# A change to a kernel

A Trainium2 kernel in Tile. Each change is traced through the code before it is run; then its result is given, and at the end why.

## The reference

~~~python
import math
import jax, jax.numpy as jnp
from jax import lax
import numpy as np
D_MODEL = 1024
BATCH = 1
SEQ = 1024
DEPTH = 2
CHUNK = 64
N_A_LAYERS = DEPTH // 2
N_B_LAYERS = DEPTH - N_A_LAYERS
RET_HEADS = 8
RET_QK_DIM = D_MODEL // RET_HEADS
RET_V_DIM = 2 * RET_QK_DIM
RET_QK_WIDTH = RET_HEADS * RET_QK_DIM
RET_WIDTH = RET_HEADS * RET_V_DIM
RET_IN_WIDTH = 2 * RET_QK_WIDTH + 2 * RET_WIDTH
DIFF_HEADS = 8
DIFF_HEAD_DIM = D_MODEL // (2 * DIFF_HEADS)
DIFF_V_DIM = 2 * DIFF_HEAD_DIM
DIFF_QK_WIDTH = DIFF_HEADS * 2 * DIFF_HEAD_DIM
DIFF_WIDTH = DIFF_HEADS * DIFF_V_DIM
DIFF_IN_WIDTH = DIFF_QK_WIDTH + DIFF_WIDTH
KV_WIDTH = DIFF_QK_WIDTH + DIFF_WIDTH
ROPE_THETA = 10000.0
Q_BLOCK = 128
EPS = 1e-6
kernel_name = "yoco_retention_diffattn_sandwich"
def rmsnorm(x, g):
    xf = x.astype(jnp.float32)
    y = xf * lax.rsqrt(jnp.mean(xf * xf, axis=-1, keepdims=True) + EPS)
    return (y * g.astype(jnp.float32)).astype(x.dtype)
def rope(x):
    s, dim = x.shape[1], x.shape[-1]
    half = dim // 2
    inv = ROPE_THETA ** (-jnp.arange(half, dtype=jnp.float32) / half)
    ang = jnp.arange(s, dtype=jnp.float32)[:, None] * inv[None, :]
    shape = (1, s) + (1,) * (x.ndim - 3) + (half,)
    cos = jnp.cos(ang).reshape(shape)
    sin = jnp.sin(ang).reshape(shape)
    xf = x.astype(jnp.float32)
    x1, x2 = xf[..., :half], xf[..., half:]
    return jnp.concatenate([x1 * cos - x2 * sin, x1 * sin + x2 * cos], axis=-1).astype(x.dtype)
def retention(q, k, v):
    b, s, h, dk = q.shape
    dv = v.shape[-1]
    n = s // CHUNK
    log_gamma = jnp.log1p(-jnp.exp2(-5.0 - jnp.arange(h, dtype=jnp.float32)))
    pos = jnp.arange(CHUNK, dtype=jnp.float32)
    diff = pos[:, None] - pos[None, :]
    decay_mask = jnp.where(diff[None] >= 0,
                           jnp.exp(jnp.maximum(diff, 0.0)[None] * log_gamma[:, None, None]),
                           0.0)
    q_decay = jnp.exp((pos[None, :] + 1.0) * log_gamma[:, None])[:, :, None]
    k_decay = jnp.exp((CHUNK - 1.0 - pos[None, :]) * log_gamma[:, None])[:, :, None]
    chunk_decay = jnp.exp(CHUNK * log_gamma)[None, :, None, None]
    def to_chunks(t):
        return t.astype(jnp.float32).reshape(b, n, CHUNK, h, t.shape[-1]).transpose(1, 0, 3, 2, 4)
    qc = to_chunks(q)
    kc = to_chunks(k) * (dk ** -0.5)
    vc = to_chunks(v)
    scores = jnp.einsum('nbhid,nbhjd->nbhij', qc, kc) * decay_mask[None, None]
    intra = jnp.einsum('nbhij,nbhje->nbhie', scores, vc)
    def step(state, inp):
        q_i, k_i, v_i = inp
        inter = jnp.einsum('bhcd,bhde->bhce', q_i * q_decay, state)
        state = state * chunk_decay + jnp.einsum('bhcd,bhce->bhde', k_i * k_decay, v_i)
        return state, inter
    state0 = jnp.zeros((b, h, dk, dv), jnp.float32)
    _, inter = lax.scan(step, state0, (qc, kc, vc))
    o = (intra + inter).transpose(1, 0, 3, 2, 4).reshape(b, s, h, dv)
    mu = jnp.mean(o, axis=-1, keepdims=True)
    var = jnp.mean(jnp.square(o - mu), axis=-1, keepdims=True)
    return (o - mu) * lax.rsqrt(var + EPS)
def diff_attention(q, k, v, lam):
    b, s, h, _, dh = q.shape
    dv = v.shape[-1]
    nblk = s // Q_BLOCK
    scale = dh ** -0.5
    qb = q.reshape(b, nblk, Q_BLOCK, h, 2, dh).transpose(1, 0, 2, 3, 4, 5)
    kf = k.astype(jnp.float32)
    vf = v.astype(jnp.float32)
    key_chunk = jnp.arange(s) // CHUNK
    neg = jnp.finfo(jnp.float32).min
    def block(args):
        q_i, i = args
        q_chunk = (i * Q_BLOCK + jnp.arange(Q_BLOCK)) // CHUNK
        mask = key_chunk[None, :] <= q_chunk[:, None]
        sc = jnp.einsum('bqhtd,bkhtd->bhtqk', q_i.astype(jnp.float32), kf) * scale
        p = jax.nn.softmax(jnp.where(mask, sc, neg), axis=-1)
        w = p[:, :, 0] - lam * p[:, :, 1]
        return jnp.einsum('bhqk,bkhe->bqhe', w, vf)
    out = lax.map(block, (qb, jnp.arange(nblk)))
    return out.transpose(1, 0, 2, 3, 4).reshape(b, s, h, dv)
def setup_inputs(seed: int = 0) -> dict:
    key = jax.random.key(seed)
    ks = jax.random.split(key, 16)
    f32 = jnp.float32
    def nrm(k, shape, scale):
        return jax.random.normal(k, shape, f32) * scale
    return {
        "x": nrm(ks[0], (BATCH, SEQ, D_MODEL), 1.0),
        "pre_norm": 1.0 + nrm(ks[1], (DEPTH, D_MODEL), 0.02),
        "post_norm": 1.0 + nrm(ks[2], (DEPTH, D_MODEL), 0.02),
        "w_in_a": nrm(ks[3], (N_A_LAYERS, D_MODEL, RET_IN_WIDTH), D_MODEL ** -0.5),
        "w_out_a": nrm(ks[4], (N_A_LAYERS, RET_WIDTH, D_MODEL), RET_WIDTH ** -0.5),
        "kv_norm": 1.0 + nrm(ks[5], (D_MODEL,), 0.02),
        "w_kv": nrm(ks[6], (D_MODEL, KV_WIDTH), D_MODEL ** -0.5),
        "w_in_b": nrm(ks[7], (N_B_LAYERS, D_MODEL, DIFF_IN_WIDTH), D_MODEL ** -0.5),
        "lam_q1": nrm(ks[8], (N_B_LAYERS, DIFF_HEAD_DIM), 0.1),
        "lam_k1": nrm(ks[9], (N_B_LAYERS, DIFF_HEAD_DIM), 0.1),
        "lam_q2": nrm(ks[10], (N_B_LAYERS, DIFF_HEAD_DIM), 0.1),
        "lam_k2": nrm(ks[11], (N_B_LAYERS, DIFF_HEAD_DIM), 0.1),
        "sub_norm_b": 1.0 + nrm(ks[12], (N_B_LAYERS, DIFF_V_DIM), 0.02),
        "w_out_b": nrm(ks[13], (N_B_LAYERS, DIFF_WIDTH, D_MODEL), DIFF_WIDTH ** -0.5),
    }
def reference(x, pre_norm, post_norm, w_in_a, w_out_a, kv_norm, w_kv, w_in_b,
              lam_q1, lam_k1, lam_q2, lam_k2, sub_norm_b, w_out_b):
    b, s, _ = x.shape
    k_shared = None
    v_shared = None
    for layer in range(DEPTH):
        h = rmsnorm(x, pre_norm[layer])
        if layer < N_A_LAYERS:
            proj = h @ w_in_a[layer]
            q = proj[..., :RET_QK_WIDTH].reshape(b, s, RET_HEADS, RET_QK_DIM)
            k = proj[..., RET_QK_WIDTH:2 * RET_QK_WIDTH].reshape(b, s, RET_HEADS, RET_QK_DIM)
            v = proj[..., 2 * RET_QK_WIDTH:2 * RET_QK_WIDTH + RET_WIDTH].reshape(b, s, RET_HEADS, RET_V_DIM)
            gate = proj[..., 2 * RET_QK_WIDTH + RET_WIDTH:]
            o = retention(rope(q), rope(k), v).reshape(b, s, RET_WIDTH)
            y = (o.astype(x.dtype) * jax.nn.silu(gate)) @ w_out_a[layer]
        else:
            j = layer - N_A_LAYERS
            if k_shared is None:
                kv = rmsnorm(x, kv_norm) @ w_kv
                k_shared = rope(kv[..., :DIFF_QK_WIDTH].reshape(b, s, DIFF_HEADS, 2, DIFF_HEAD_DIM))
                v_shared = kv[..., DIFF_QK_WIDTH:].reshape(b, s, DIFF_HEADS, DIFF_V_DIM)
            lambda_init = 0.8 - 0.6 * math.exp(-0.3 * layer)
            lam = (jnp.exp(jnp.sum(lam_q1[j].astype(jnp.float32) * lam_k1[j].astype(jnp.float32)))
                   - jnp.exp(jnp.sum(lam_q2[j].astype(jnp.float32) * lam_k2[j].astype(jnp.float32)))
                   + lambda_init)
            proj = h @ w_in_b[layer - N_A_LAYERS]
            q = rope(proj[..., :DIFF_QK_WIDTH].reshape(b, s, DIFF_HEADS, 2, DIFF_HEAD_DIM))
            gate = proj[..., DIFF_QK_WIDTH:]
            o = diff_attention(q, k_shared, v_shared, lam)
            o = rmsnorm(o, sub_norm_b[j]) * (1.0 - lambda_init)
            o = o.reshape(b, s, DIFF_WIDTH).astype(x.dtype)
            y = (o * jax.nn.silu(gate)) @ w_out_b[j]
        x = x + rmsnorm(y, post_norm[layer])
    return x
_drawn_inputs = setup_inputs
def setup_inputs(seed=0):
    import zlib
    import numpy as np
    out = dict(_drawn_inputs(seed))
    spreads = {}
    factors = {'kv_norm': 3.019, 'lam_k1': 8.0, 'lam_q2': 8.0, 'sub_norm_b': 5.363}
    for name, (base, spread) in spreads.items():
        noise = np.random.default_rng([zlib.crc32(name.encode()), seed]).standard_normal(out[name].shape)
        drawn = base * np.exp(spread * noise) if base else spread * noise
        out[name] = __import__('jax').numpy.asarray(drawn.astype(out[name].dtype))
    for name, factor in factors.items():
        out[name] = (out[name] * factor).astype(out[name].dtype)
    return out
~~~

## The kernel

This version passes the check below. Parts that the changes do not touch are left out, as marked.

~~~python
# ... lines 1 to 6 stand in the diff
from concourse import mybir
from concourse._compat import with_exitstack
from concourse.masks import make_identity
F32 = mybir.dt.float32
F32R = mybir.dt.float32r
AF = mybir.ActivationFunctionType
ALU = mybir.AluOpType
AX = mybir.AxisListType
P = 128
D = 1024
S = 1024
NC = S // P
NS = D // P
H = 8
# ... lines 21 to 24 left out
def f32(ap):
    return ap.bitcast(F32)
@with_exitstack
def yoco_kernel(ctx: ExitStack, tc: tile.TileContext, a: dict):
    nc = tc.nc
    const = ctx.enter_context(tc.tile_pool(name="const", bufs=1))
    sb = ctx.enter_context(tc.tile_pool(name="sb", bufs=1))
    dram = ctx.enter_context(tc.tile_pool(name="dram", bufs=1, space=bass.MemoryType.DRAM))
    psum = ctx.enter_context(tc.tile_pool(name="psum", bufs=1, space=bass.MemoryType.PSUM))
    ogd = dram.tile([S, 2 * D], F32, name="ogd")
    y0d = dram.tile([S, D], F32, name="y0d")
    x2d = dram.tile([S, D], F32, name="x2d")
    og2d = dram.tile([S, D], F32, name="og2d")
    qd = dram.tile([H, 4, 64, S], F32, name="qd")
    kd = dram.tile([H, 2, 2, 64, S], F32, name="kd")
# ... lines 40 to 46 stand in the diff
        return sbuf("x", shape, dt, nm)
    def wt(shape, nm, dt=F32R):
        return sbuf("w", shape, dt, nm)
    def wta(shape, nm, dt=F32R):
        return sbuf("wa", shape, dt, nm)
    def st_(shape, nm):
        return sbuf("st", shape, F32, nm)
    def kt(shape, nm, dt=F32):
        return sbuf("k", shape, dt, nm)
    def sm(n):
        return sbuf("m", [P, n], F32, "m")
    PB = {"g": 2, "s2": 2, "s": 2}
    def ps(tag, n=512):
        return psum.tile([P, n], F32, name=f"p{tag}_{next(uid)}", tag=tag, bufs=PB[tag])
    gains = const.tile([P, 25], F32, name="gains")
    g_pre0, g_pre1, g_kv, g_sub = gains[:, 0:8], gains[:, 8:16], gains[:, 16:24], gains[:, 24:25]
    ident = const.tile([P, P], F32, name="ident")
    mhalf = const.tile([P, 4], F32, name="mhalf")
    rstd = const.tile([P, NC], F32, name="rstd")
    avec = const.tile([P, NC, H], F32, name="avec")
    svec = const.tile([P, NC, H], F32, name="svec")
    s2vec = const.tile([P, NC, H], F32, name="s2vec")
    dvs = const.tile([P, 2, H], F32, name="dvs")
    mask = const.tile([P, P], F32, name="mask")
    def split(hi, lo, src, scale=None):
        if scale is None:
            nc.scalar.activation(hi, src, AF.Copy)
            nc.vector.tensor_tensor(out=lo, in0=src, in1=f32(hi), op=ALU.subtract)
        else:
            nc.scalar.activation(hi, src, AF.Copy, scale=scale)
            nc.vector.scalar_tensor_tensor(
                out=lo, in0=src, scalar=scale, in1=f32(hi), op0=ALU.mult, op1=ALU.subtract
            )
    def mm3(out, ops, first=True, last=True):
        n = 3 * len(ops)
        i = 0
        for lh, ll, rh, rl in ops:
            for l, r in ((lh, rh), (lh, rl), (ll, rh)):
                nc.tensor.matmul(out, l, r, start=(first and i == 0), stop=(last and i == n - 1))
                i += 1
    def rsqrt(out, in_, mul, add, n=1):
# ... lines 88 to 94 left out
    def load_x(c, parts=1):
        th, o = c // 4, (c % 4) * P
        n = NS // parts
        st = st_([P, NS, P], "stx")
        for i in range(parts):
            sl = slice(i * n, (i + 1) * n)
            nc.sync.dma_start(st[:, sl], a["xT"][c, :, sl])
            split(xT[th][0][:, sl, o : o + P], xT[th][1][:, sl, o : o + P], st[:, sl])
    def stats_x(c):
        xr = st_([P, D], "xr")
        nc.sync.dma_start(xr, a["x"][c * P : (c + 1) * P, :])
        junk = kt([P, D], "junk")
        ssq = sm(1)
        nc.scalar.activation(junk, xr, AF.Square, accum_out=ssq)
        r = rstd[:, c : c + 1]
        rsqrt(r, ssq, 1.0 / D, EPS)
        nc.vector.tensor_scalar(out=avec[:, c, :], in0=dvs[:, 0, :], scalar1=r, scalar2=r, op0=ALU.mult, op1=ALU.mult)
        nc.vector.tensor_scalar(out=svec[:, c, :], in0=dvs[:, 1, :], scalar1=r, scalar2=None, op0=ALU.mult)
        nc.vector.tensor_tensor(out=s2vec[:, c, :], in0=svec[:, c, :], in1=svec[:, c, :], op=ALU.mult)
    def load_qkv(h, s, tiles):
        w = wt([P, 2, 512], f"wq{h}{s}")
        tiles.append(w)
        st = st_([P, 512], "stw")
        nc.sync.dma_start(st, a["wa"][h, s, :, 0:512])
        split(w[:, 0, :], w[:, 1, :], st, g_pre0[:, s : s + 1])
    def load_gate(h, s, tiles):
        w = wta([P, 2, 2, 256], f"wg{h}{s}")
        st = st_([P, 2, 256], "stg")
        nc.sync.dma_start(st, a["wa"][h, s : s + 2, :, 512:768].rearrange("s p c -> p s c"))
# ... lines 124 to 136 stand in the diff
    load_qkv(0, 0, wq)
    load_qkv(0, 1, wq)
    load_x(1)
    for s in range(2, NS):
        load_qkv(0, s, wq)
    make_identity(nc, ident)
    nc.vector.memset(mhalf, -0.5)
    nc.sync.dma_start(dvs, a["dvs"])
    nc.sync.dma_start(cosA, a["cosA"])
    nc.sync.dma_start(ssinA, a["ssinA"])
    stats_x(0)
    for s in range(0, NS, 2):
        load_gate(0, s, wg)
    nc.sync.dma_start(mask, a["mask"])
    load_x(2)
    stats_x(1)
    w_next = (wq, wg)
    def xs(c, s):
        th, o = c // 4, (c % 4) * P
        return xT[th][0][:, s, o : o + P], xT[th][1][:, s, o : o + P]
    def gemm_qkv(pqs, wq, slabs):
        for s in slabs:
            for c, pq in pqs:
                mm3(pq, [(*xs(c, s), wq[s][:, 0, :], wq[s][:, 1, :])], s == 0, s == NS - 1)
# ... lines 161 to 168 stand in the diff
        u["us"] = r1[:, 512:1024].rearrange("p (a d) -> p a d", a=2)
        u["kk"], u["qq"], u["ss"] = (r2[:, i * 256 : i * 256 + 256].rearrange("p (a d) -> p a d", a=2) for i in range(3))
        q4 = pq[:, 0:256].rearrange("p (f e d) -> p f e d", f=2, e=2)
        o4 = lambda t: t.rearrange("p (e f d) -> p f e d", e=2, f=2)
        cb = cosA[:, c, :].unsqueeze(1).unsqueeze(1).to_broadcast([P, 2, 2, 64])
        snb = ssinA[:, c].unsqueeze(2).to_broadcast([P, 2, 2, 64])
        nc.vector.tensor_tensor(out=o4(t1), in0=q4, in1=cb, op=ALU.mult)
        nc.vector.tensor_tensor(out=o4(t2), in0=q4[:, ::-1], in1=snb, op=ALU.mult)
        nc.gpsimd.tensor_tensor(out=qk, in0=t1, in1=t2, op=ALU.add)
        split(u["v"][:, 0, :], u["v"][:, 1, :], pq[:, 256:512], avec[:, c, u["h"] : u["h"] + 1])
    def gate_and_transpose(u):
        c, qk, qkT = u["c"], u["qk"], u["qkT"]
        pgt = u["pp"][:, 0:256]
        mm3(pgt, [(*xs(c, s), u["wg"][s][:, 0, :], u["wg"][s][:, 1, :]) for s in range(NS)])
        pt = ps("s", 256)
        nc.tensor.transpose(pt[:, 0:P], qk[:, 0:P], ident)
        nc.tensor.transpose(pt[:, P:256], qk[:, P:256], ident)
        nc.scalar.activation(qkT, pt, AF.Copy)
        nc.scalar.activation(u["og"], pgt, AF.Silu, scale=rstd[:, c : c + 1])
        if c < NC - 1:
            kk = u["kk"]
            nc.scalar.activation(kk[:, 0, :], qk[:, P:256], AF.Copy)
# ... lines 191 to 203 left out
    def combine(u):
        h, c = u["h"], u["c"]
        v, us, kk, qq, ss, og = (u[x] for x in ("v", "us", "kk", "qq", "ss", "og"))
# ... lines 207 to 209 left out
        ops = [(ss[:, 0, :], ss[:, 1, :], v[:, 0, :], v[:, 1, :])]
# ... lines 211 to 217 left out
        if c < NC - 1:
            mm3(pk, [(kk[:, 0, :], kk[:, 1, :], v[:, 0, :], v[:, 1, :])])
            Un = sbuf("u", [P, 256], F32, "U")
            if c == 0:
                nc.vector.tensor_copy(Un, pk)
            else:
                nc.vector.scalar_tensor_tensor(out=Un, in0=U, scalar=g128, in1=pk, op0=ALU.mult, op1=ALU.add)
            state["U"] = Un
        st6, mv, r = sm(6), sm(2), sm(1)
        nc.vector.bn_stats(st6, pU)
        nc.vector.bn_aggr(mv, st6)
        rsqrt(r, mv[:, 1:2], s2vec[:, c, h : h + 1], EPS)
        nc.vector.scalar_tensor_tensor(out=og, in0=pU, scalar=mv[:, 0:1], in1=og, op0=ALU.subtract, op1=ALU.mult)
        nc.vector.tensor_scalar(
            out=og, in0=og, scalar1=r, scalar2=svec[:, c, h : h + 1], op0=ALU.mult, op1=ALU.mult
        )
        nc.sync.dma_start(ogd[c * P : (c + 1) * P, h * DV : (h + 1) * DV], og)
    prev = None
    early = [ps("g"), ps("g")]
    gemm_qkv(list(enumerate(early)), w_next[0], range(NS))
    for i in range(H * NC):
# ... lines 239 to 244 stand in the diff
            gemm_qkv([(c, u["pq"])], wq, range(0, NS // 2))
        if prev:
            score(prev)
        if i >= 2:
            gemm_qkv([(c, u["pq"])], wq, range(NS // 2, NS))
        rotate(u)
        if prev:
            combine(prev)
        gate_and_transpose(u)
        prev = u
        if h == 0 and c + 2 < NC:
# ... lines 256 to 263 stand in the diff
        st = st_([P, D], "sto")
        nc.sync.dma_start(st, src[f * P : (f + 1) * P, :])
        split(hi, lo, st, gain)
        return hi, lo
    def transposed(dst_h, dst_l, src):
        for q in range(2):
            pt = ps("s2", 512)
            for j in range(4):
                f = q * 4 + j
                nc.tensor.transpose(pt[:, j * P : (j + 1) * P], src[:, f * P : (f + 1) * P], ident)
            pv = pt.rearrange("p (j q) -> p j q", j=4)
            split(dst_h[:, q * 4 : q * 4 + 4, :], dst_l[:, q * 4 : q * 4 + 4, :], pv)
    def run(steps, lags):
        for i in range(NC + max(lags)):
# ... lines 278 to 295 stand in the diff
        og, oh, ol = T.pop(t)
        y = kt([P, D], "y")
        for hf in range(2):
            py = ps("g")
            cs = slice(hf * 512, hf * 512 + 512)
            mm3(py, [(oh[:, f, :], ol[:, f, :], wo0[f][0][:, cs], wo0[f][1][:, cs]) for f in range(8)])
# ... lines 302 to 315 stand in the diff
            cs = slice(hf * 512, hf * 512 + 512)
            mm3(py, [(oh[:, f, :], ol[:, f, :], wo1[f][0][:, cs], wo1[f][1][:, cs]) for f in range(8)])
            nc.vector.tensor_tensor(out=y[:, cs], in0=py, in1=y[:, cs], op=ALU.add)
        ssq, r = sm(1), sm(1)
        nc.scalar.activation(og, y, AF.Square, accum_out=ssq)
        rsqrt(r, ssq, 1.0 / D, EPS)
        nc.vector.scalar_tensor_tensor(out=y, in0=y, scalar=r, in1=gp0, op0=ALU.mult, op1=ALU.mult)
        nc.vector.tensor_tensor(out=xr, in0=y, in1=xr, op=ALU.add)
        nc.sync.dma_start(x2d[ts_, :], xr)
        ssq2, r2 = sm(1), sm(1)
        nc.scalar.activation(og, xr, AF.Square, accum_out=ssq2)
        rsqrt(r2, ssq2, 1.0 / D, EPS)
        nc.scalar.activation(y, xr, AF.Copy, scale=r2)
        T[t] = y
    def fin1(t):
        th, o = t // 4, (t % 4) * P
        if t % 4 == 0:
            x2T.append([xt([P, NS, 512], f"x2T{th}{hl}") for hl in range(2)])
        transposed(x2T[th][0][:, :, o : o + P], x2T[th][1][:, :, o : o + P], T.pop(t))
    run([lambda t: prep(0, t), gemm0], [0, 1])
    run([lambda t: prep(1, t), gemm1, fin1], [0, 1, 2])
    tabB = const.tile([P, 2 * S], F32, name="tabB", tag="tab")
# ... lines 338 to 415 stand in the diff
        lam = st_([P, 256], "lam")
        nc.sync.dma_start(lam, a["lam"].to_broadcast([P, 256]))
        le = sm(2)
        lp = st_([P, 2, 64], "lp")
        lv = lam.rearrange("p (a b d) -> p a b d", a=2, b=2)
        nc.vector.tensor_tensor(out=lp, in0=lv[:, :, 0, :], in1=lv[:, :, 1, :], op=ALU.mult)
        nc.vector.tensor_reduce(out=le, in_=lp, axis=AX.X, op=ALU.add)
        nc.scalar.activation(le, le, AF.Exp)
# ... lines 424 to 430 stand in the diff
        nt = 512 * (th + 1)
        q = wta([P, 2, 512], "q")
        nc.sync.dma_start(f32(q), qd[h, :, :, tk].rearrange("(t s) d k -> (s d) t k", t=2))
        if th == 0:
            kh = wta([P, 2, 512], "kh")
            kht = [kh[:, 0], kh[:, 1]]
            src = kd[h, 0, :, :, 0:nt].rearrange("t d k -> d t k")
            nc.sync.dma_start(f32(kh)[0:64], src)
            nc.sync.dma_start(f32(kh)[64:128], src)
            kv = wta([P, 2, 512], "kv")
            kl, v = kv[:, 0], f32(kv)[:, 1].rearrange("p (c e) -> p c e", c=4)
        else:
            kht = [wta([P, S], "kh"), wta([P, S], "kh")]
            for t in range(2):
                nc.sync.dma_start(f32(kht[t])[0:64], kd[h, 0, t])
                nc.sync.dma_start(f32(kht[t])[64:128], kd[h, 0, t])
            kl = wta([P, S], "kl")
# ... lines 448 to 465 stand in the diff
            cs = slice(c0, min(nk, c0 + 512))
            nc.tensor.matmul(sc[:, cs], q[:, t, qs], kht[t][:, cs], start=True, stop=False)
            nc.tensor.matmul(sc[:, cs], q[rows, t, qs], kl[rows, cs], start=False, stop=True)
        nc.vector.memset(sc[0:64, nk - 64 : nk], NEG)
        nc.vector.tensor_reduce(out=nm[:, t : t + 1], in_=sc[:, :nk], axis=AX.X, op=ALU.max, negate=True)
        pr = u["P"][t][:, :nk]
        nc.scalar.activation(pr, sc[:, :nk], AF.Exp, bias=nm[:, t : t + 1], accum_out=s_[:, t : t + 1])
        if t == 1:
            rc, cf, w = u["rc"], u["cf"], u["P"][0][:, :nk]
            nc.vector.reciprocal(rc, s_)
            nc.vector.tensor_scalar(
                out=cf, in0=s_[:, 0:1], scalar1=rc[:, 1:2], scalar2=nlam, op0=ALU.mult, op1=ALU.mult
# ... lines 478 to 485 stand in the diff
        pt = ps("s")
        for k in range(k0, k1, P):
# ... lines 488 to 518 stand in the diff
        heads = {}
        def fetch(k):
            if k < len(blocks) and blocks[k][:2] not in heads:
                h, th = blocks[k][:2]
                if (th, h // 2) not in projected:
                    return False
                heads[h, th] = load_head(h, th)
            return True
        for k in range(len(blocks) + 2):
            while not fetch(k):
                yield None
            fetch(k + 2)
            c_ = None
            if k < len(blocks):
                h, th, j = blocks[k]
                c_ = {"n": k, "h": h, "th": th, "j": j, "nk": (th * 4 + j + 1) * P, "hd": heads[h, th]}
            if c_:
                scores(c_, 0)
                yield 0.11 * (c_["nk"] // P)
            if a_:
                values(a_)
                yield 0.22 * (a_["nk"] // P)
            if c_:
                scores(c_, 1)
                yield 0.11 * (c_["nk"] // P)
            if b_:
                turn(b_, 0)
                yield 0.44
                if b_["nk"] > 512:
                    turn(b_, 1)
# ... lines 549 to 574 stand in the diff
                f = q * 4 + j
                nc.tensor.transpose(pt[:, j * P : (j + 1) * P], og[:, f * P : (f + 1) * P], ident)
            pv = pt.rearrange("p (j q) -> p j q", j=4)
            split(oh[:, q * 4 : q * 4 + 4, :], ol[:, q * 4 : q * 4 + 4, :], pv)
        T[t] = oh, ol
    def out_gemm(t):
        ts_ = slice(t * P, (t + 1) * P)
        oh, ol = T.pop(t)
        y = kt([P, D], "y")
        xr = st_([P, D], "xr")
# ... lines 585 to 601 stand in the diff
            cs = slice(hf * 512, hf * 512 + 512)
# ... lines 603 to 643 stand in the diff
    tok = np.arange(S, dtype=f)
    def table(half):
        inv = np.power(f(10000.0), -np.arange(half, dtype=f) / f(half))
        ang = tok[:, None] * inv[None, :]
        return np.cos(ang), np.sin(ang)
    c, s = table(64)
    cosA = np.ascontiguousarray(c.reshape(NC, P, 64).transpose(1, 0, 2))
    s = s.reshape(NC, P, 64).transpose(1, 0, 2)
    ssinA = np.ascontiguousarray(np.stack([-s, s], axis=2))
    c, s = table(32)
    cosB = np.ascontiguousarray(np.tile(c.T, (4, 1)))
    sinB = np.ascontiguousarray(np.tile(s.T, (4, 1)))
    lg = np.log1p(-np.exp2(-5.0 - np.arange(H)))
# ... lines 657 to 659 left out
    return {
        "cosA": cosA.astype(f),
        "ssinA": ssinA.astype(f),
        "cosB": cosB.astype(f),
        "sinB": sinB.astype(f),
# ... lines 665 to 667 left out
def _layout(i):
# ... lines 669 to 676 left out
    wa = np.concatenate([qk.reshape(D, H, 256), v, g], axis=2)
    wa = wa.reshape(NS, P, H, 768).transpose(2, 0, 1, 3)
# ... lines 679 to 683 left out
    wb = np.stack([np.concatenate([rot(m[:, :1024]), m[:, 1024:].reshape(D, 4, 256)], axis=2) for m in (wi, wkv)])
    wb = wb.reshape(2, NS, P, 4, 512).transpose(0, 3, 1, 2, 4)
# ... lines 686 to 715 left out
~~~

## The check

Each version is built for the chip and then run in the instruction-level simulator with its race detector on. The run must end, and the outputs must be finite and agree with the reference within bounds. A version can fail by a data race, a semaphore race, a deadlock, NaN or inf, wrong values, a read of memory that it has not written, or a refusal by the build. The simulator fills memory that was never written with NaN and refuses most reads of bytes that still belong to an earlier tile. Tile gives a tile its slot at its first write; tiles of one tag take their slots in the order in which the code first writes them, while other ready work may be reordered; a deadlock over slots is found when the kernel is built. The race detector takes semaphore waits and drains, with what follows from them, as order. Queue order serves between TensorE's matmuls and transposes, except in the row-tile case below; on another engine it does not order a compute instruction's write after an earlier compute instruction's read, whatever the distance. It also counts as data races, when nothing orders them, two engines on one PSUM bank and 32-partition quadrant, reads included; two matmuls from different row tiles of one tiling mode into one bank and quadrant; and two Pool instructions in which different Q7 cores both read or both write the same 16 partitions, the cores being counted from each operand's start partition. A wait on an engine's compute instruction covers its earlier compute instructions. Most reads of SBUF or PSUM bytes last written under another tensor's name are refused, padding included.

## Change 1, to the kernel above

~~~diff
--- before.py
+++ after.py
@@ -1,6 +1,5 @@
 import math
 from contextlib import ExitStack
-from itertools import islice
 import numpy as np
 import concourse.bass as bass
 import concourse.tile as tile
@@ -40,7 +39,7 @@
     vd = dram.tile([S, D], F32, name="vd")
     gd = dram.tile([S, D], F32, name="gd")
     uid = iter(range(1 << 30))
-    BUFS = {"x": 4, "w": 12, "wa": 8, "st": 5, "k": 6, "m": 48, "u": 2}
+    BUFS = {"x": 4, "w": 10, "wa": 8, "st": 4, "k": 4, "p0": 2, "p1": 1, "wT": 2, "ob": 2, "m": 48, "u": 2}
     def sbuf(tag, shape, dt, nm):
         return sb.tile(shape, dt, name=f"{nm}_{next(uid)}", tag=tag, bufs=BUFS[tag])
     def xt(shape, nm, dt=F32R):
@@ -124,13 +123,15 @@
         for i in range(2):
             split(w[:, i, 0], w[:, i, 1], st[:, i], g_pre0[:, s + i : s + i + 1])
             tiles.append(w[:, i])
-    def load_wa(h):
-        wq, wg = [], []
-        for s in range(NS):
-            load_qkv(h, s, wq)
-            if s % 2 == 1:
-                load_gate(h, s - 1, wg)
-        return wq, wg
+    def load_step(h, c, wq, wg):
+        free = BUFS["w"] - NS
+        if 1 <= c <= free:
+            load_qkv(h, c - 1, wq)
+        if 1 <= c <= 4:
+            load_gate(h, 2 * c - 2, wg)
+        if c == NC - 1:
+            for s in range(free, NS):
+                load_qkv(h, s, wq)
     nc.sync.dma_start(gains, a["gains"])
     load_x(0, parts=2)
     wq, wg = [], []
@@ -161,8 +162,8 @@
     def rotate(u):
         c = u["c"]
         pq, pp, wg = u["pq"], u["pp"], u["wg"]
-        a1 = kt([P, 1024], "a1")
-        r1, r2 = kt([P, 1024], "r1", F32R), kt([P, 768], "r2", F32R)
+        a1 = sbuf("p0", [P, 1024], F32, "a1")
+        r1, r2 = sbuf("wT", [P, 1024], F32R, "r1"), kt([P, 768], "r2", F32R)
         t1, t2, qk, og = (a1[:, i * 256 : i * 256 + 256] for i in range(4))
         u.update(qk=qk, qkT=t1, sc=t2[:, 0:P], og=og)
         u["v"] = r1[:, 0:512].rearrange("p (a d) -> p a d", a=2)
@@ -239,6 +240,7 @@
         h, c = divmod(i, NC)
         if c == 0:
             wq, wg = w_next
+            w_next = ([], [])
         u = {"h": h, "c": c, "wg": wg, "pp": ps("s2", 1024)}
         u["pq"] = early[i] if i < 2 else ps("g")
         if i >= 2:
@@ -256,8 +258,8 @@
             if c + 3 < NC:
                 load_x(c + 3)
             stats_x(c + 2)
-        if c == (1 if h else 5) and h + 1 < H:
-            w_next = load_wa(h + 1)
+        if h + 1 < H:
+            load_step(h + 1, c, *w_next)
     score(prev)
     combine(prev)
     def load_wo(src, f, gain, hi, lo):
@@ -278,18 +280,18 @@
             for f, lag in zip(steps, lags):
                 if 0 <= i - lag < NC:
                     f(i - lag)
-    gp0 = const.tile([P, D], F32, name="gp0", tag="gp")
+    gp0 = sbuf("p1", [P, D], F32, "gp0")
     nc.sync.dma_start(gp0, a["post"][0:1, :].to_broadcast([P, D]))
     xw = [xt([P, 4, D], f"xw{hl}") for hl in range(2)]
     wo0 = [load_wo(a["woa"], f, None, xw[0][:, f, :], xw[1][:, f, :]) for f in range(4)]
-    wo0 += [load_wo(a["woa"], f, None, wta([P, D], "woh"), wta([P, D], "wol")) for f in range(4, 8)]
+    wo0 += [load_wo(a["woa"], f, None, wt([P, D], "woh"), wt([P, D], "wol")) for f in range(4, 8)]
     wo1 = []
     x2T = []
     T = {}
     def prep(grp, t):
         og = st_([P, D], "og")
         nc.sync.dma_start(og, ogd[t * P : (t + 1) * P, grp * D : (grp + 1) * D])
-        oh, ol = kt([P, NS, P], "oh", F32R), kt([P, NS, P], "ol", F32R)
+        oh, ol = sbuf("p0", [P, NS, P], F32R, "oh"), sbuf("wT", [P, NS, P], F32R, "ol")
         transposed(oh, ol, og)
         T[t] = [og, oh, ol]
     def gemm0(t):
@@ -302,14 +304,14 @@
             nc.scalar.activation(y[:, cs], py, AF.Copy)
         nc.sync.dma_start(y0d[t * P : (t + 1) * P, :], y)
         f = 8 + t
-        wtag = wt if t < 6 else wta
+        wtag = wta if t < 4 else wt
         wo1.append(load_wo(a["woa"], f, None, wtag([P, D], "woh"), wtag([P, D], "wol")))
     def gemm1(t):
         ts_ = slice(t * P, (t + 1) * P)
         og, oh, ol = T[t]
         y = kt([P, D], "y")
         nc.sync.dma_start(y, y0d[ts_, :])
-        xr = st_([P, D], "xr")
+        xr = kt([P, D], "xr")
         nc.sync.dma_start(xr, a["x"][ts_, :])
         for hf in range(2):
             py = ps("g")
@@ -338,78 +340,76 @@
     cosB, sinB = tabB[:, 0:S], tabB[:, S:]
     nc.sync.dma_start(cosB, a["cosB"])
     nc.sync.dma_start(sinB, a["sinB"])
-    gp = const.tile([P, D], F32, name="gp1", tag="gp")
+    def project(X, p, ths, late=None):
+        gain = g_pre1 if X == 0 else g_kv
+        wb = []
+        for s in range(NS):
+            st = st_([P, 512], "stb")
+            nc.sync.dma_start(st, a["wb"][X, p, s])
+            w = wt([P, 2, 512], f"wb{X}{p}{s}")
+            split(w[:, 0, :], w[:, 1, :], st, gain[:, s : s + 1])
+            wb.append(w)
+        if late:
+            late()
+        for th in ths:
+            tk = slice(th * 512, th * 512 + 512)
+            xh, xl = x2T[th]
+            vg = st_([P, 4, 256], "vg")
+            for j in range(4):
+                js = slice(j * P, j * P + P)
+                pv = ps("g", 256)
+                for s in range(0, NS, 2):
+                    ops = [(xh[:, i, js], xl[:, i, js], wb[i][:, 0, 256:], wb[i][:, 1, 256:]) for i in (s, s + 1)]
+                    mm3(pv, ops, s == 0, s == NS - 2)
+                    if s < NS - 2:
+                        yield 0.65
+                nc.scalar.activation(vg[:, j], pv, AF.Copy)
+                if j < 3:
+                    yield 0.65
+            dst = (gd if X == 0 else vd)[tk, p * 256 : p * 256 + 256].rearrange("(j q) e -> q j e", j=4)
+            nc.sync.dma_start(dst, vg)
+            yield 0.65
+        for th in ths:
+            tk = slice(th * 512, th * 512 + 512)
+            xh, xl = x2T[th]
+            pab = []
+            for half in range(2):
+                cs = slice(half * P, half * P + P)
+                pp = ps("g")
+                for s in range(NS):
+                    mm3(pp, [(wb[s][:, 0, cs], wb[s][:, 1, cs], xh[:, s, :], xl[:, s, :])], s == 0, s == NS - 1)
+                    if s < NS - 1:
+                        yield 0.65
+                pab.append(pp)
+                if half == 0:
+                    yield 0.65
+            pA, pB = pab
+            scale = 0.125 if X == 0 else 1.0
+            ta, tb = kt([P, 2, 512], "ta"), kt([P, 2, 512], "tb")
+            for dst, src, tab in ((ta[:, 0], pA, cosB), (tb[:, 0], pA, sinB), (ta[:, 1], pB, sinB), (tb[:, 1], pB, cosB)):
+                nc.vector.scalar_tensor_tensor(
+                    out=dst, in0=src, scalar=scale, in1=tab[:, tk], op0=ALU.mult, op1=ALU.mult
+                )
+            nc.gpsimd.tensor_tensor(out=ta[:, 0], in0=ta[:, 0], in1=ta[:, 1], op=ALU.subtract)
+            nc.gpsimd.tensor_tensor(out=tb[:, 0], in0=tb[:, 0], in1=tb[:, 1], op=ALU.add)
+            for half, yy in enumerate((ta[:, 0], tb[:, 0])):
+                yhl = kt([P, 2, 512], "yhl", F32R)
+                split(yhl[:, 0], yhl[:, 1], yy)
+                r0 = half * 32
+                for hl in range(2):
+                    for t in range(2):
+                        rows = f32(yhl)[t * 64 : t * 64 + 64, hl, :]
+                        if X == 0:
+                            slot = 2 * t + (hl if t == 0 else 1 - hl)
+                            dst = qd[2 * p : 2 * p + 2, slot, r0 : r0 + 32, tk]
+                        else:
+                            dst = kd[2 * p : 2 * p + 2, hl, t, r0 : r0 + 32, tk]
+                        nc.sync.dma_start(dst, rows)
+            if X == 1:
+                projected.add((th, p))
+            yield 0.65
     projected = set()
-    def project(th):
-        tk = slice(th * 512, th * 512 + 512)
-        xh, xl = x2T[th]
-        for p in range(4):
-            for X in range(2):
-                gain = g_pre1 if X == 0 else g_kv
-                wb = []
-                for s in range(NS):
-                    st = st_([P, 512], "stb")
-                    nc.sync.dma_start(st, a["wb"][X, p, s])
-                    w = wt([P, 2, 512], f"wb{X}{p}{s}")
-                    split(w[:, 0, :], w[:, 1, :], st, gain[:, s : s + 1])
-                    wb.append(w)
-                pab = []
-                for half in range(2):
-                    cs = slice(half * P, half * P + P)
-                    pp = ps("g")
-                    for s in range(NS):
-                        mm3(pp, [(wb[s][:, 0, cs], wb[s][:, 1, cs], xh[:, s, :], xl[:, s, :])], s == 0, s == NS - 1)
-                        if s < NS - 1:
-                            yield 0.65
-                    pab.append(pp)
-                    if half == 0:
-                        yield 0.65
-                pA, pB = pab
-                scale = 0.125 if X == 0 else 1.0
-                ta, tb = kt([P, 2, 512], "ta"), kt([P, 2, 512], "tb")
-                for dst, src, tab in ((ta[:, 0], pA, cosB), (tb[:, 0], pA, sinB), (ta[:, 1], pB, sinB), (tb[:, 1], pB, cosB)):
-                    nc.vector.scalar_tensor_tensor(
-                        out=dst, in0=src, scalar=scale, in1=tab[:, tk], op0=ALU.mult, op1=ALU.mult
-                    )
-                nc.gpsimd.tensor_tensor(out=ta[:, 0], in0=ta[:, 0], in1=ta[:, 1], op=ALU.subtract)
-                nc.gpsimd.tensor_tensor(out=tb[:, 0], in0=tb[:, 0], in1=tb[:, 1], op=ALU.add)
-                for half, yy in enumerate((ta[:, 0], tb[:, 0])):
-                    yhl = kt([P, 2, 512], "yhl", F32R)
-                    split(yhl[:, 0], yhl[:, 1], yy)
-                    r0 = half * 32
-                    for hl in range(2):
-                        for t in range(2):
-                            rows = f32(yhl)[t * 64 : t * 64 + 64, hl, :]
-                            if X == 0:
-                                slot = 2 * t + (hl if t == 0 else 1 - hl)
-                                dst = qd[2 * p : 2 * p + 2, slot, r0 : r0 + 32, tk]
-                            else:
-                                dst = kd[2 * p : 2 * p + 2, hl, t, r0 : r0 + 32, tk]
-                            nc.sync.dma_start(dst, rows)
-                yield 0.65
-                vg = kt([P, 4, 256], "vg")
-                for j in range(4):
-                    c = th * 4 + j
-                    js = slice(j * P, j * P + P)
-                    pv = ps("g", 256)
-                    for s in range(0, NS, 2):
-                        ops = [(xh[:, i, js], xl[:, i, js], wb[i][:, 0, 256:], wb[i][:, 1, 256:]) for i in (s, s + 1)]
-                        mm3(pv, ops, s == 0, s == NS - 2)
-                        if s < NS - 2:
-                            yield 0.65
-                    if X == 1:
-                        nc.vector.tensor_copy(vg[:, j], pv)
-                    elif th == 0:
-                        nc.scalar.activation(vg[:, j], pv, AF.Silu)
-                    else:
-                        nc.scalar.activation(vg[:, j], pv, AF.Copy)
-                    if j < 3:
-                        yield 0.65
-                dst = (gd if X == 0 else vd)[tk, p * 256 : p * 256 + 256].rearrange("(j q) e -> q j e", j=4)
-                nc.sync.dma_start(dst, vg)
-                if X == 1:
-                    projected.add((th, p))
-                yield 0.65
+    attended = set()
     nlam = const.tile([P, 1], F32, name="nlam")
     gsub = const.tile([P, 1], F32, name="gsub")
     def lambdas():
@@ -424,7 +424,6 @@
         nc.vector.tensor_tensor(out=nlam, in0=le[:, 1:2], in1=le[:, 0:1], op=ALU.subtract)
         nc.vector.tensor_scalar(out=nlam, in0=nlam, scalar1=-LAM_INIT, scalar2=None, op0=ALU.add)
         nc.vector.tensor_scalar(out=gsub, in0=g_sub, scalar1=1.0 - LAM_INIT, scalar2=None, op0=ALU.mult)
-    arena = []
     def load_head(h, th):
         tk = slice(th * 512, th * 512 + 512)
         hs = slice(h * P, h * P + P)
@@ -448,18 +447,15 @@
             v = wta([P, NC, P], "v", F32)
         nc.sync.dma_start(f32(kl), kd[h, 1, :, :, 0:nt].rearrange("t d k -> (t d) k"))
         nc.sync.dma_start(v, vd[0:nt, hs].rearrange("(c p) e -> p c e", p=P))
-        g = None
-        if th == 0:
-            g = wta([P, 4, P], "gt", F32)
-            nc.sync.dma_start(g, gd[tk, hs].rearrange("(c p) e -> p c e", p=P))
-        return q, kht, kl, v, g, sm(4), sm(4)
+        return q, kht, kl, v, sm(4), sm(4), sbuf("ob", [P, 4, P], F32, "ob")
     def scores(u, t):
-        q, kht, kl, v, g, sq, r = u["hd"]
-        n, nk, j = u["n"], u["nk"], u["j"]
+        q, kht, kl, v, sq, r, ob = u["hd"]
+        nk, j = u["nk"], u["j"]
         qs = slice(j * P, (j + 1) * P)
         rows = slice(t * 64, t * 64 + 64)
         if t == 0:
-            u.update(nm=sm(2), sum=sm(2), rc=sm(2), cf=sm(1), P=[arena[0][:, n % 2 * 2 + i] for i in range(2)])
+            pr = [sbuf("p0", [P, S], F32, "p0"), sbuf("p1", [P, S], F32, "p1")]
+            u.update(nm=sm(2), sum=sm(2), rc=sm(2), cf=sm(1), P=pr)
         nm, s_ = u["nm"], u["sum"]
         sc = ps("s2", 1024)
         for c0 in range(0, nk, 512):
@@ -478,8 +474,10 @@
             )
             nc.vector.scalar_tensor_tensor(out=w, in0=pr, scalar=cf, in1=w, op0=ALU.mult, op1=ALU.add)
     def turn(u, i):
-        n, w = u["n"], u["P"][0]
-        wT = arena[1][:, n % 2]
+        w = u["P"][0]
+        if i == 0:
+            u["wT"] = sbuf("wT", [P, S], F32, "wT")
+        wT = u["wT"]
         k0, k1 = i * 512, min(u["nk"], i * 512 + 512)
         if k0 >= k1:
             return
@@ -488,31 +486,28 @@
             nc.tensor.transpose(pt[:, k - k0 : k - k0 + P], w[:, k : k + P], ident)
         nc.scalar.activation(wT[:, k0:k1], pt[:, : k1 - k0], AF.Copy)
     def values(u):
-        q, kht, kl, v, g, sq, r = u["hd"]
-        n, h, j, th = u["n"], u["h"], u["j"], u["th"]
+        q, kht, kl, v, sq, r, ob = u["hd"]
+        h, j, th, wT = u["h"], u["j"], u["th"], u["wT"]
         b = th * 4 + j
-        wT = arena[1][:, n % 2]
-        ob = arena[1][:, 2 + n // 4 % 2].rearrange("p (o j e) -> p o j e", o=2, j=4)
         po = ps("s", P)
         for kb in range(b + 1):
             nc.tensor.matmul(po, wT[:, kb * P : (kb + 1) * P], v[:, kb, :], start=(kb == 0), stop=(kb == b))
-        o = ob[:, 0, j]
-        nc.scalar.activation(o, po, AF.Copy, scale=u["rc"][:, 0:1])
-        nc.scalar.activation(ob[:, 1, j], o, AF.Square, accum_out=sq[:, j : j + 1])
+        nc.scalar.activation(ob[:, j], po, AF.Copy, scale=u["rc"][:, 0:1])
+        junk = sbuf("u", [P, P], F32, "junk")
+        nc.scalar.activation(junk, ob[:, j], AF.Square, accum_out=sq[:, j : j + 1])
         last = th == 1 and h == H - 1
+        if h == H - 1 and j == 3:
+            attended.add(th)
         if not last and j < 3:
             return
         j0, j1 = (j, j + 1) if last else (0, 4)
         m = j1 - j0
         rsqrt(r[:, j0:j1], sq[:, j0:j1], 1.0 / P, EPS, m)
-        o, w_ = ob[:, 0, j0:j1], ob[:, 1, j0:j1]
-        rb = r[:, j0:j1].unsqueeze(2).to_broadcast([P, m, P])
-        if th == 0:
-            nc.gpsimd.tensor_tensor(out=o, in0=o, in1=g[:, j0:j1], op=ALU.mult)
-        nc.gpsimd.tensor_tensor(out=w_, in0=o, in1=rb, op=ALU.mult)
+        o = ob[:, j0:j1]
+        nc.gpsimd.tensor_tensor(out=o, in0=o, in1=r[:, j0:j1].unsqueeze(2).to_broadcast([P, m, P]), op=ALU.mult)
         t0 = th * 512
         dst = og2d[t0 + j0 * P : t0 + j1 * P, h * P : h * P + P].rearrange("(c p) e -> p c e", p=P)
-        nc.sync.dma_start(dst, w_)
+        nc.sync.dma_start(dst, o)
     def attention(units):
         a_, b_ = None, None
         blocks = [(h, th, j) for h, th in units for j in range(4)]
@@ -549,26 +544,35 @@
                     yield 0.3
             a_, b_ = b_, c_
     wob = []
-    gp1 = const.tile([P, D], F32, name="gp1", tag="gp")
-    def load_wob():
+    out_const = {}
+    def load_wob(i):
+        t = [xt([P, 4, D], f"wob{hl}") for hl in range(2)]
+        for f in range(4):
+            wob.append(load_wo(a["wob"], i * 4 + f, gsub, t[0][:, f, :], t[1][:, f, :]))
+    def load_rest():
+        gp1 = wt([P, D], "gp1", F32)
         nc.sync.dma_start(gp1, a["post"][1:2, :].to_broadcast([P, D]))
+        out_const["gp"] = gp1
         t = [xt([P, 4, D], f"wob{hl}") for hl in range(2)]
-        for f in range(8):
-            if f < 4:
-                wob.append(load_wo(a["wob"], f, gsub, t[0][:, f, :], t[1][:, f, :]))
-            else:
-                wob.append(load_wo(a["wob"], f, gsub, wt([P, D], "wobh"), wt([P, D], "wobl")))
-            yield 0.5
+        for f in range(4):
+            wob.append(load_wo(a["wob"], 4 + f, gsub, t[0][:, f, :], t[1][:, f, :]))
+            yield 0.6
+    def gate_rows(ts):
+        for t in ts:
+            g = st_([P, D], "g")
+            nc.sync.dma_start(g, gd[t * P : (t + 1) * P, :])
+            nc.scalar.activation(g, g, AF.Silu)
+            nc.sync.dma_start(gd[t * P : (t + 1) * P, :], g)
     def out_prep(t):
         ts_ = slice(t * P, (t + 1) * P)
         og = st_([P, D], "og")
         nc.sync.dma_start(og, og2d[ts_, :])
+        g = st_([P, D], "g")
+        nc.sync.dma_start(g, gd[ts_, :])
         if t >= 4:
-            g = st_([P, D], "g")
-            nc.sync.dma_start(g, gd[ts_, :])
             nc.scalar.activation(g, g, AF.Silu)
-            nc.vector.tensor_tensor(out=og, in0=og, in1=g, op=ALU.mult)
-        oh, ol = kt([P, NS, P], "oh", F32R), kt([P, NS, P], "ol", F32R)
+        nc.gpsimd.tensor_tensor(out=og, in0=og, in1=g, op=ALU.mult)
+        oh, ol = wt([P, NS, P], "oh"), wt([P, NS, P], "ol")
         for q in range(2):
             pt = ps("s")
             for j in range(4):
@@ -585,17 +589,19 @@
         nc.sync.dma_start(xr, x2d[ts_, :])
         sq2, sq, r = sm(2), sm(1), sm(1)
         junk = kt([P, 512], "junk")
-        for hf in range(2):
-            cs = slice(hf * 512, hf * 512 + 512)
-            py = ps("g")
-            for f in range(8):
-                mm3(py, [(oh[:, f, :], ol[:, f, :], wob[f][0][:, cs], wob[f][1][:, cs])], f == 0, f == 7)
-                if f < 7:
-                    yield 0.65
-            nc.scalar.activation(junk, py, AF.Square, accum_out=sq2[:, hf : hf + 1])
-            nc.vector.tensor_tensor(out=y[:, cs], in0=py, in1=gp1[:, cs], op=ALU.mult)
-            if hf == 0:
-                yield 0.65
+        pys = [ps("g"), ps("g")]
+        for f0 in (0, 4):
+            for hf in range(2):
+                cs = slice(hf * 512, hf * 512 + 512)
+                for f in range(f0, f0 + 4):
+                    mm3(pys[hf], [(oh[:, f, :], ol[:, f, :], wob[f][0][:, cs], wob[f][1][:, cs])], f == 0, f == 7)
+                    if f < 7:
+                        yield 0.65
+                if f0 == 4:
+                    nc.scalar.activation(junk, pys[hf], AF.Square, accum_out=sq2[:, hf : hf + 1])
+                    nc.vector.tensor_tensor(out=y[:, cs], in0=pys[hf], in1=out_const["gp"][:, cs], op=ALU.mult)
+                    if hf == 0:
+                        yield 0.65
         nc.vector.tensor_tensor(out=sq, in0=sq2[:, 0:1], in1=sq2[:, 1:2], op=ALU.add)
         rsqrt(r, sq, 1.0 / D, EPS)
         for hf in range(2):
@@ -603,41 +609,48 @@
             nc.vector.scalar_tensor_tensor(out=y[:, cs], in0=y[:, cs], scalar=r, in1=xr[:, cs], op0=ALU.mult, op1=ALU.add)
             nc.sync.dma_start(a["out"][ts_, cs], y[:, cs])
         yield 0.65
-    def out_proj(ts):
-        ts = list(ts)
-        out_prep(ts[0])
-        for i, t in enumerate(ts):
-            if i + 1 < len(ts):
-                out_prep(ts[i + 1])
+    def out_proj():
+        while 0 not in attended:
+            yield None
+        out_prep(0)
+        for t in range(NC):
+            while t == 3 and 1 not in attended:
+                yield None
+            if t + 1 < NC:
+                out_prep(t + 1)
             yield from out_gemm(t)
     def chain(*gens):
         for g in gens:
             yield from g
-    def weave(main, side, fill, steps=1 << 30):
-        credit = 0.0
+    def weave(main, side, fill, bounds):
+        credit, i = 0.0, 0
         for c in main:
-            credit = 0.6 if c is None else credit + fill
-            while credit > 0 and steps > 0:
+            credit = 0.6 if c is None else credit + fill[sum(i >= b for b in bounds)]
+            i += c is not None
+            while credit > 0:
                 v = next(side, None)
                 if v is None:
                     break
                 credit -= v
-                steps -= 1
-    for _ in project(0):
-        pass
+    def jobs():
+        for p in range(1, 3):
+            for X in range(2):
+                yield from project(X, p, (0, 1))
+        for X in range(2):
+            yield from project(X, 3, (0,))
+        yield from project(0, 3, (1,), late=lambda: load_wob(0))
+        gate_rows(range(4))
+        yield from project(1, 3, (1,))
+        yield from load_rest()
+        yield from out_proj()
+    for X in range(2):
+        for _ in project(X, 0, (0, 1)):
+            pass
     lambdas()
-    arena += [xt([P, 4, S], f"arena{i}", F32) for i in range(2)]
-    att = attention([(h, 0) for h in range(H)] + [(h, 1) for h in range(H)])
-    gemm = project(1)
-    att1 = 5
-    att = attention([(h, 0) for h in range(H)] + [(h, 1) for h in range(H)])
-    split_at = (H * 4 + att1 * 4) * 4 + att1 * 4
-    weave(islice(att, split_at), gemm, 0.65)
+    att = attention([(2 * p + i, th) for p in range(4) for th in range(2) for i in range(2)])
+    gemm = jobs()
+    weave(att, gemm, (1.15, .85, .8, .5), (144, 216, 248))
     for _ in gemm:
-        pass
-    outs = chain(load_wob(), out_proj(range(NC)))
-    weave(att, outs, 0.7, 8 + 16 * 3)
-    for _ in outs:
         pass
 def _constants():
     f = np.float32
~~~

### Trace

1. The diff, hunk by hunk:
 - `islice` import dropped.
 - `BUFS`: w 12→10, st 5→4, k 6→4; new p0 2, p1 1, wT 2, ob 2.
 - `load_wa` becomes `load_step`, which spreads a head's weights over chunks (w, wa, st).
 - `rotate`: `a1` to p0, `r1` to wT; `w_next = ([], [])` at c == 0.
 - `gp0` to p1; `wo0` f 4..7 from wa to w; `prep` oh/ol to p0/wT; `wo1` uses wa for t < 4, else w; `gemm1` `xr` to k.
 - `project(X, p, ths, late)`: weights kept over both halves, V/gate first, `vg` in st, no Silu.
 - `load_head` loses `g` and gains `ob`; the arenas become p0, p1, wT and ob; junk goes to u.
 - `load_wob`, `load_rest`, `gate_rows`; `out_prep` oh/ol in w and product on Pool; `out_gemm` with two open PSUM groups.
 - `out_proj`, `attended`, `weave` with bounds, `jobs`, and a new unit order.

2. Space, per partition. Full w, wa, st, k, p and wT tiles are 4 KiB. Before: w 48 + wa 32 + st 20 + k 24 + gp 4 = 128 KiB. After: 40 + 32 + 16 + 16 + p0 8 + p1 4 + wT 8 + ob 2·2 = 128 KiB. Tags x (4·16), u, m and tab keep their sizes. The junk tile [P,128] is smaller than U's [P,256]. The total is unchanged in bytes, so it fits.

3. Weights of retention. `free = 10 - 8 = 2`. During head h, c=1 loads slab 0 and c=2 slab 1 of h+1; c=7 loads slabs 2..7. Is head h's slab still needed when slab 2 of h+1 wants its slot? `gemm_qkv` of chunk 7 stands earlier in the same iteration, and it is the last reader. List order is 0, 1, 2..7, so `wq[s]` indexes correctly. Gates: `load_gate(h, 2*c-2)` gives 0, 2, 4, 6; four tiles for h plus four for h+1 make 8 wa slots, and head h-1's were last read at its chunk 7. At h=7 nothing is loaded and nothing reads `w_next`.

4. Retention scratch. `rotate(u)` writes a new `a1` (p0) and `r1` (wT) while `combine(prev)` still needs prev's: two live, two slots. The tiles two units back ended with the previous iteration's `combine`. k holds two r2 tiles plus a transient junk: 3 of 4.

5. Phase `gemm0`. wo0 f 4..7 holds 8 of 10 w slots until `gemm0(7)`. wo1 t=0..3 takes 8 wa slots, whose gate tiles are finished. t=4 takes the last two w slots; t=5 wants two more before `gemm0(7)` in the code. Is this a cycle? The blocked split needs a wo0 tile released, which needs `gemm0(7)`. That needs `og` of prep(0,7), its oh/ol, y, py and wo0; none is a w tile written after the blocked ones. The st order is og6, sto5, og7, sto6, sto7: when og7 needs a slot only sto5 is stuck, and og6 is transient because no visible line of `gemm0` uses it after the transposes. oh7/ol7 replace oh5/ol5, whose reader `gemm0(5)` is not blocked. Then `gemm0(7)` runs, eight w slots free up, and t=5..7 take six. No cycle, only a delay.

6. Phase `gemm1`. p0/wT: oh(i) and oh(i-1) live, two slots. k: y(i-1) is kept for `fin1`, plus y(i) and xr(i): 3 of 4. st: og(i) and og(i-1) live, used as junk in `gemm1`: 2 of 4. x: xw took two xT slots, x2T0 the other two, x2T1 those of xw, which `gemm0(7)` read last. gp0 keeps the single p1 slot through `gemm1(7)`; the next p1 write is in `scores`, later.

7. `project`. Eight w tiles serve both `ths`; the next call's first two use the spare slots and the rest wait for the finished call. st holds `vg` only across yields, and no other st user runs inside a project call except `late`, before the th loops. k: ta, tb and two yhl are 4 live, 4 slots; attention takes no k tile, so interleaving cannot wedge it. PSUM tag g: pA and pB both live, two slots; attention uses s and s2 only. No slot is over-held.

8. Are DRAM rows there when read? `projected.add((th, p))` happens with X == 1, after X == 0 for the same p and th (in `jobs`, `project(0, 3, (1,))` precedes `project(1, 3, (1,))`), and V is stored in the first loop. `fetch` returns False before that; `weave` then sets credit 0.6 and advances the side, which never yields None before all projections are done. So no endless wait.

9. wa in attention. Units run (0,0),(1,0),(0,1),(1,1),(2,0)...; th=0 uses 3 tiles, th=1 uses 5. `fetch(k+2)` loads unit m+1 at block j=2 of unit m; unit m-1's last `values` was one iteration before. Two th=1 units want 10 of 8: kl and v of the second wait until unit m's scores on j=3 release q, kht, kl. Those scores need unit m's own loaded tiles and p0, p1, s2 and m slots, but none of the second unit's tiles, so the wait ends. No cycle.

10. p0, p1, wT, ob. Iteration order is scores(c,0), values(a), scores(c,1), turn(b,0), turn(b,1). p0: c and b live, 2 slots. p1: written and last read inside scores(c,1), 1 slot. wT: `turn(b, 0)` writes it, `values` reads it next iteration, columns 0 to nk-1; the first turn covers up to 512, the second the rest when nk > 512, so nothing unwritten is read. ob: first written at j=0, finished at j=3 of its unit, 2 slots. sq columns 0..3 are all written before `rsqrt` at j=3; for the last unit only column j is read. m: sq gets its slot at j=0, not at fetch, so about four blocks of four small tiles plus r and temporaries lie between; far below 48, though `rsqrt`'s temporaries are left out.

11. Late x reuse. `load_wob(0)` runs as `late` of `project(0,3,(1,))`; x2T0's last reader is `project(1,3,(0,))`, earlier. `load_rest` takes x2T1's slots after `project(1,3,(1,))`. `wob` is appended f=0..3, then 4..7. gsub comes from `lambdas()`, called before. gp1 holds one w slot, oh/ol of t and t+1 hold four: 5 of 10.

12. Gate values. `gate_rows(range(4))` reads rows 0..511, all 1024 columns; p=0..3 of X=0, th=0 are stored before it. It applies Silu and writes back through an SBUF tile, with the write depending on the read. `out_prep` applies Silu only for t >= 4, so each gate gets it once. The norm is computed from ungated o, as in the reference, and the product moves afterwards. Pool operands are SBUF tiles from partition 0: the Trainium skill's PSUM page bars Pool from PSUM, and none of them lies there. Does moving the product to Pool expose a stale read between Q7 cores? The cores work on the same 16 partitions in each product, and Tile orders the rest.

13. `out_gemm`: two g tiles sit in two banks. The Trainium skill's PSUM page warns that `first_mm` clears bits over its bank; with separate banks, starting hf=1 at f=0 leaves hf=0's sum alone. Flags: f == 0 starts, f == 7 ends, each once per half. k: xr, junk, y plus the old y: 4 slots. No other g user is interleaved, because `jobs` is sequential.

14. Waiting in `out_proj`. `attended.add(0)` comes in the same `values` call as its final og2d store, without a yield between. `out_prep(4)` is reached only at t == 3 after 1 is attended. Attention finishes in its own loop, so the remaining `for _ in gemm` never spins. `fill` has 4 entries for 3 bounds, index at most 3.

15. Weighing. No visible fault. The riskiest access is the wo1 split at t=5 into a w slot held by wo0, closed by `gemm0(7)` depending on no later w tile; second is the ten-over-eight wa demand, closed by unit m's scores needing none of the second unit's tiles. The forecast is a pass, the remaining doubt being slot deadlock in parts left out.

Verdict before the run: it passes the check (chance of passing: 87 in 100).

### Result

The version passed the check.

## Why change 1 passed

A near version produced NaN or inf:

~~~text
NonfiniteError: og2d_69 has 16384 nan elements, 12.5%
~~~

From that version to this one (the hunks that bear on the fault; 9 others are left out):

~~~diff
--- before.py
+++ after.py
@@ -385,23 +406,9 @@
                             dst = kd[2 * p : 2 * p + 2, hl, t, r0 : r0 + 32, tk]
                         nc.sync.dma_start(dst, rows)
-            yield 0.65
-            vg = st_([P, 4, 256], "vg")
-            for j in range(4):
-                js = slice(j * P, j * P + P)
-                pv = ps("g", 256)
-                for s in range(0, NS, 2):
-                    ops = [(xh[:, i, js], xl[:, i, js], wb[i][:, 0, 256:], wb[i][:, 1, 256:]) for i in (s, s + 1)]
-                    mm3(pv, ops, s == 0, s == NS - 2)
-                    if s < NS - 2:
-                        yield 0.65
-                nc.scalar.activation(vg[:, j], pv, AF.Copy)
-                if j < 3:
-                    yield 0.65
-            dst = (gd if X == 0 else vd)[tk, p * 256 : p * 256 + 256].rearrange("(j q) e -> q j e", j=4)
-            nc.sync.dma_start(dst, vg)
             if X == 1:
                 projected.add((th, p))
             yield 0.65
     projected = set()
+    attended = set()
     nlam = const.tile([P, 1], F32, name="nlam")
     gsub = const.tile([P, 1], F32, name="gsub")
@@ -490,4 +497,6 @@
         nc.scalar.activation(junk, ob[:, j], AF.Square, accum_out=sq[:, j : j + 1])
         last = th == 1 and h == H - 1
+        if h == H - 1 and j == 3:
+            attended.add(th)
         if not last and j < 3:
             return
@@ -599,9 +610,10 @@
             nc.sync.dma_start(a["out"][ts_, cs], y[:, cs])
         yield 0.65
-    attended = []
     def out_proj():
+        while 0 not in attended:
+            yield None
         out_prep(0)
         for t in range(NC):
-            while t == 3 and not attended:
+            while t == 3 and 1 not in attended:
                 yield None
             if t + 1 < NC:
@@ -611,8 +623,9 @@
         for g in gens:
             yield from g
-    def weave(main, side, fill):
-        credit = 0.0
+    def weave(main, side, fill, bounds):
+        credit, i = 0.0, 0
         for c in main:
-            credit = 0.6 if c is None else credit + fill
+            credit = 0.6 if c is None else credit + fill[sum(i >= b for b in bounds)]
+            i += c is not None
             while credit > 0:
                 v = next(side, None)
@@ -636,6 +650,5 @@
     att = attention([(2 * p + i, th) for p in range(4) for th in range(2) for i in range(2)])
     gemm = jobs()
-    weave(att, gemm, 1.0)
-    attended.append(True)
+    weave(att, gemm, (1.15, .85, .8, .5), (144, 216, 248))
     for _ in gemm:
         pass
~~~

`out_proj` runs on the side generator while attention is still being traced, so `out_prep` can be written into the program before the stores to `og2d` that it needs. Two gates prevent this. `while 0 not in attended: yield None` stands before `out_prep(0)`. `while t == 3 and 1 not in attended` stands before `out_prep(4)`. `attended.add(th)` runs at `h == H - 1 and j == 3`, in the same `values` call as that unit's final store and with no yield between. Head 7 is the last head of each `th`.

The near version called `out_prep(0)` ungated and guarded only the later rows, by `attended.append(True)` after the weave. Its message counts 16384 NaN elements as 12.5%, so the read covered 131072 elements, which is 128 rows by 1024 columns. The missing part is 128 by 128, one head's block. That is likely head 7, whose `th == 0` rows are stored together at `j == 3`; the message names neither the head nor the row tile. Tile orders a read after writes already traced. It cannot order it after a write the code has not yet issued, so the read met unwritten DRAM. That rule comes from the code's order and the message. The new `fill` values also alter the pacing, but the gates hold whatever the pacing.

On a chip. No chip run of this version is shown, and a pass in the simulator leaves that open.

The trace in hindsight. Step 14 decided it: it placed `attended.add(0)` in the call of the final `og2d` store and put `out_prep(4)` behind the second gate. Recounted, step 13 has one false count: in `out_gemm`, `xr` is an st tile (`xr = st_([P, D], "xr")`), so k holds `junk`, `y` and the old `y`, 3 of 4 slots. The slip does not touch the verdict. Step 15 ranked the wo1 slot delay and the wa demand of ten over eight as riskiest, while the near run broke at the `og2d` read that step 14 closed. The pass settles the slot doubts of steps 5, 9 and 10 for the build, and the m tag count, which rested on the left-out temporaries of `rsqrt` and did not count the small tiles of the interleaved `out_gemm`.

To carry over. When a generator that reads a DRAM scratch tensor is interleaved with the one that fills it, check that a gate set in the call of the last needed store stands before the first read, for each group of rows and independent of the pacing.
